# A change to a kernel

A Trainium2 kernel in Tile for eight cores. Each change is traced through the code before it is run; then its result is given, and at the end why.

## The inputs

From the reference program:

~~~python
D_MODEL = 1024
BATCH = 1
SEQ = 1024
DEPTH = 1
ATTN_HEADS = 8
ATTN_HEAD_DIM = 64
ATTN_V_DIM = 2 * ATTN_HEAD_DIM
ATTN_WIDTH = ATTN_HEADS * 2 * ATTN_HEAD_DIM
Q_BLOCK = 128
CONV_WIDTH = 512
CONV_K = 3
POOL_WINDOWS = (2, 4, 8, 16)
POOL_GROUP = 128
POOL_WIDTH = POOL_GROUP * len(POOL_WINDOWS)
N_BRANCH = 3
D_FF = -(-8 * D_MODEL // (3 * 256)) * 256
EPS = 1e-6
OFF_Q = 0
OFF_K = OFF_Q + ATTN_WIDTH
OFF_V = OFF_K + ATTN_WIDTH
OFF_CB = OFF_V + ATTN_WIDTH
OFF_CC = OFF_CB + CONV_WIDTH
OFF_CH = OFF_CC + CONV_WIDTH
OFF_POOL = OFF_CH + CONV_WIDTH
OFF_GATE = OFF_POOL + POOL_WIDTH
IN_COLS = OFF_GATE + N_BRANCH * D_MODEL
kernel_name = "hybrid_diffattn_conv_pool_gated"
_drawn_inputs = setup_float32
def setup_float32(seed: int = 0) -> dict:
    key = jax.random.key(0)
    ks = jax.random.split(key, 24)
    f32 = jnp.float32
    nrm = lambda k, shape, fan_in: jax.random.normal(k, shape, f32) * fan_in ** -0.5
    gain = lambda k, shape: 1.0 + 0.02 * jax.random.normal(k, shape, f32)
    L, D = DEPTH, D_MODEL
    return {
        "x": jax.random.normal(ks[0], (BATCH, SEQ, D), f32),
        "g_pre_mix": gain(ks[1], (L, D)),
        "w_in": nrm(ks[2], (L, D, IN_COLS), D),
        "b_gate": 0.02 * jax.random.normal(ks[3], (L, N_BRANCH * D), f32),
        "lambda_q1": 0.1 * jax.random.normal(ks[4], (L, ATTN_HEAD_DIM), f32),
        "lambda_k1": 0.1 * jax.random.normal(ks[5], (L, ATTN_HEAD_DIM), f32),
        "lambda_q2": 0.1 * jax.random.normal(ks[6], (L, ATTN_HEAD_DIM), f32),
        "lambda_k2": 0.1 * jax.random.normal(ks[7], (L, ATTN_HEAD_DIM), f32),
        "subln_g": gain(ks[8], (L, ATTN_V_DIM)),
        "w_attn_proj": nrm(ks[9], (L, ATTN_WIDTH, D), ATTN_WIDTH),
        "conv_w": nrm(ks[10], (L, CONV_K, CONV_WIDTH), CONV_K),
        "w_conv_proj": nrm(ks[11], (L, CONV_WIDTH, D), CONV_WIDTH),
        "pool_w": nrm(ks[12], (L, len(POOL_WINDOWS), POOL_GROUP, POOL_GROUP), POOL_GROUP),
        "pool_scale": 1.0 + 0.1 * jax.random.normal(ks[13], (L, POOL_WIDTH), f32),
        "w_pool_proj": nrm(ks[14], (L, POOL_WIDTH, D), POOL_WIDTH),
        "w_out": nrm(ks[15], (L, D, D), D),
        "g_post_mix": gain(ks[16], (L, D)),
        "g_pre_ffn": gain(ks[17], (L, D)),
        "w_gate_up": nrm(ks[18], (L, D, 2 * D_FF), D),
        "w_down": nrm(ks[19], (L, D_FF, D), D_FF),
        "g_post_ffn": gain(ks[20], (L, D)),
    }
def setup_float32(seed=0):
    import zlib
    import numpy as np
    out = dict(_drawn_inputs(seed))
    spreads = {}
    factors = {'b_gate': 8.0,
     'lambda_k1': 4.161,
     'lambda_q2': 4.429,
     'subln_g': 6.254,
     'g_post_mix': 3.472,
     'g_pre_ffn': 3.462,
     'g_post_ffn': 18.538,
     'pool_scale': 2.692}
    for name, (base, spread) in spreads.items():
        noise = np.random.default_rng([zlib.crc32(name.encode()), seed]).standard_normal(out[name].shape)
        drawn = base * np.exp(spread * noise) if base else spread * noise
        out[name] = __import__('jax').numpy.asarray(drawn.astype(out[name].dtype))
    for name, factor in factors.items():
        out[name] = (out[name] * factor).astype(out[name].dtype)
    return out
def setup_inputs():
    return {k: jnp.asarray(v).astype(jnp.bfloat16) for k, v in setup_float32(0).items()}
~~~

## The kernel

This version passes the check below. Lines that stand in the diff are not repeated here, as marked.

~~~python
import numpy as np
from concourse import mybir
import concourse.bass as bass
BF = mybir.dt.bfloat16
F32 = mybir.dt.float32
AF = mybir.ActivationFunctionType
ALU = mybir.AluOpType
AX = mybir.AxisListType
ET = mybir.EngineType
G8 = [list(range(8))]
EPS = 1e-6
NEG = -30000.0
OFF_Q, OFF_K, OFF_V = 0, 1024, 2048
# ... lines 14 to 37 stand in the diff
    with (
        tc.sbuf_pool(name="big", bufs=1) as big,
        tc.sbuf_pool(name="mix", bufs=1) as mix,
        tc.sbuf_pool(name="con", bufs=1) as con,
        tc.sbuf_pool(name="tmp", bufs=2) as tmp,
        tc.psum_pool(name="ps", bufs=1) as psp,
    ):
        def bt(shape, dt, name, off):
            return big.tile(shape, dt, name=name, offset=off)
        def mt(shape, dt, name, off, **kw):
            return mix.tile(shape, dt, name=name, offset=off, **kw)
        def ps1(shape=(128, 512), dt=F32):
# ... lines 50 to 56 stand in the diff
        wcp = bt([128, 4, 1024], BF, "wcp", 64 * KB)
        wpp = bt([128, 4, 1024], BF, "wpp", 72 * KB)
        wo = bt([128, 8, 1024], BF, "wo", 80 * KB)
# ... lines 60 to 109 stand in the diff
        sync.dma_start(out=xown[:], in_=x_in[bass.ds(pid * 128, 128), :])
        for nm_, t_ in (("w_attn_proj", wap), ("w_out", wo)):
            for hf_ in range(2):
                sync.dma_start(out=t_[:, hf_ * 4:(hf_ + 1) * 4, :],
# ... lines 114 to 126 stand in the diff
            pool.tensor_tensor(out=dst, in0=dst, in1=mhalf[:], op=ALU.pow)
        cols = con.tile([128, 32], F32, name="cols")
# ... lines 129 to 135 stand in the diff
        gprec = con.tile([128, 8], F32, name="gprec")
        def small_g():
            p = ps1((128, 32), BF)
            pe.transpose(p[:, 0:8], rows[0:8, :], ident[0:8, 0:8])
            dve.tensor_copy(out=gprec[:], in_=p[:, 0:8])
        def small_rest():
            p = ps1((128, 32), BF)
# ... lines 143 to 155 stand in the diff
            dve.tensor_scalar(out=subs[:], in0=cols[:, R_SUB:R_SUB + 1], scalar1=0.8, scalar2=None, op0=ALU.mult)
# ... lines 157 to 182 stand in the diff
        def proj_T(col, h):
            p = ps1()
# ... lines 185 to 196 stand in the diff
                s = 4 * h + j
# ... lines 198 to 244 stand in the diff
        def S(i):
            W = (i + 1) * 128
            if i < 4:
                s = ps2()
                sc = [s[:, 0:W], s[:, 512:512 + W]]
            else:
                sc = [ps2()[:, 0:W] for _ in range(2)]
            for c in range(2):
                for n0 in range(0, W, 512):
                    n = min(512, W - n0)
                    pe.matmul(sc[c][:, n0:n0 + n], qT[c * 64:(c + 1) * 64, i * 128:W], kT[c * 64:(c + 1) * 64, n0:n0 + n],
                              start=True, stop=(n0 + n < W))
            for c in range(2):
                pe.matmul(sc[c][:, i * 128:W], ident[:], maskn[:], start=False, stop=True)
            nm = tmp.tile([128, 2], F32, name="nm")
            ll = tmp.tile([128, 2], F32, name="ll")
            if i < 4:
                dve.tensor_reduce(out=nm[:], in_=s[:].rearrange("p (c w) -> p c w", c=2)[:, :, 0:W], axis=AX.X, op=ALU.max, negate=True)
            Ps = []
            for c in range(2):
                if i >= 4:
                    dve.tensor_reduce(out=nm[:, c:c + 1], in_=sc[c], axis=AX.X, op=ALU.max, negate=True)
                P = big.tile([128, 1024], BF, name=f"P{c}", tag=f"P{c}", offset=(T + 6 + 4 * c) * KB, bufs=2)
                act.activation(out=P[:, :W], in_=sc[c], func=AF.Exp, bias=nm[:, c:c + 1], accum_out=ll[:, c:c + 1])
                Ps.append(P)
            rr = tmp.tile([128, 2], F32, name="rr")
            dve.reciprocal(out=rr[:], in_=ll[:])
            D = tmp.tile([128, 2, 128], BF, name="D")
# ... lines 273 to 296 stand in the diff
            st_[i] = PTt
            for j0 in range(0, i + 1, 4):
                nb = min(4, i + 1 - j0)
                p = ps1()
                for jj in range(nb):
                    for c in range(2):
                        pe.matmul(p[:, jj * 128:(jj + 1) * 128], Ps[c][:, (j0 + jj) * 128:(j0 + jj + 1) * 128], D[:, c, :],
                                  start=(c == 0), stop=(c == 1))
                d = PTt[:, j0:j0 + nb, :].rearrange("p a b -> p (a b)")
                if j0:
                    act.copy(out=d, in_=p[:, :nb * 128])
                else:
                    dve.tensor_copy(out=d, in_=p[:, :nb * 128])
        def PV(i):
            PTt = st_[i]
            o = ps1((128, 128))
            for j in range(i + 1):
                pe.matmul(o[:], PTt[:, j, :], V[:, j, :], start=(j == 0), stop=(j == i))
            oj = tmp.tile([128, 128], F32, name="oj")
            os_ = tmp.tile([128, 1], F32, name="os")
            orr = tmp.tile([128, 1], F32, name="orr")
            act.activation(out=oj[:], in_=o[:], func=AF.Square, accum_out=os_[:])
            rstd_of(orr[:], os_[:], 128)
            y = tmp.tile([128, 128], BF, name="y")
            dve.tensor_scalar(out=y[:], in0=o[:], scalar1=orr[:], scalar2=float(np.sqrt(128.0)), op0=ALU.mult, op1=ALU.mult)
            st_[i] = y
        def Y(i):
# ... lines 324 to 360 stand in the diff
        gus = guf + gul
        wd = [bt([128, 4, 1024], BF, f"wd{k}", (48 + 8 * k) * KB) for k in (2, 3, 0, 1)]
        wd.append(bt([128, 4, 1024], BF, "wd4", 80 * KB))
        wd.append(bt([128, 2, 1024], BF, "wd5", 88 * KB))
# ... lines 365 to 449 stand in the diff
                pgu = []
                for u in range(2):
                    p = ps1()
                    for j in range(nb):
                        for k in range(8):
                            pe.matmul(p[:, j * 128:(j + 1) * 128], gus[b][:, k, u, j * 128:(j + 1) * 128], hT[:, k, :],
                                      start=(k == 0), stop=(k == 7))
                    pgu.append(p)
                n = nb * 128
                t = tmp.tile([128, 512], F32, name="ft", tag="f32s", bufs=2)
                act.activation(out=t[:, :n], in_=pgu[0][:, :n], func=AF.Tanh, scale=0.5)
                t2 = tmp.tile([128, 512], F32, name="ft2", tag="f32s", bufs=2)
# ... lines 462 to 478 stand in the diff
            for n in range(2):
                s = slice(n * 512, (n + 1) * 512)
                dve.scalar_tensor_tensor(out=ob[:, s], in0=fg[:, s], scalar=st[:, 15:16], in1=xm[:, s], op0=ALU.mult, op1=ALU.add)
                inc = cc.remote_dma_broadcast_einops(oall[n][:], ob[:, s], remote_sem=cc.sems[n], repeat="R p c -> S p R c")
                cc.wait_inc(cc.sems[n], inc, acquire=[oall[n][:]])
        for n in range(2):
            sync.dma_start(out=out[0].rearrange("(r p) c -> p r c", p=128)[:, :, n * 512:(n + 1) * 512], in_=oall[n][:])
~~~

## The check

Each version is built for the chip and then run in the instruction-level simulator with its race detector on. The run must end, and the outputs must be finite and agree with the reference within bounds. A version can fail by a data race, a semaphore race, a deadlock, NaN or inf, wrong values, a read of memory that it has not written, or a refusal by the build. The simulator fills memory that was never written with NaN and refuses most reads of bytes that still belong to an earlier tile. Tile gives a tile its slot at its first write; tiles of one tag take their slots in the order in which the code first writes them, while other ready work may be reordered; a deadlock over slots is found when the kernel is built.

## Change 1, to the kernel above

~~~diff
--- before.py
+++ after.py
@@ -14,24 +14,31 @@
 OFF_CB, OFF_CC, OFF_CH, OFF_POOL, OFF_GATE = 3072, 3584, 4096, 4608, 5120
 DFF = 2816
 KB = 1024
+PIECES = ((0, 512), (512, 256), (768, 256))
 def input_shard_spec():
     return {}
-def _pool_table():
-    t = np.zeros((8, 64, 20), np.float32)
+def _bands():
+    bf = mybir.dt.np(BF)
+    t = np.zeros((8, 128, 8, 128), np.float64)
+    a = np.arange(128)
+    dist = a[None, :] - a[:, None]
     for r in range(8):
         w = 2 ** (r // 2 + 1)
-        t[r, :, 0] = float(w >= 4)
-        t[r, :, 1] = float(w >= 8)
-        t[r, :, 2] = float(w >= 16)
-        t[r, :, 3] = 1.0 / w
-        for j in range(16):
-            t[r, :, 4 + j] = w / min(j + 1, w)
-    return t
+        t[r, :, 0] = dist == 1
+        t[r, :, 1] = dist == 2
+        t[r, :, 2] = dist + 128 == 1
+        t[r, :, 3] = dist + 128 == 2
+        t[r, :, 4] = ((dist >= 0) & (dist < w)) / w - (dist == 0)
+        t[r, :, 5] = (dist + 128 < w) / w
+        first = ((dist >= 0) & (dist < w)) / np.minimum(a + 1, w)[None, :] - (dist == 0)
+        t[r, :, 6] = first.astype(bf).astype(np.float64)
+        t[r, :, 7] = first - t[r, :, 6]
+    return t.astype(bf)
 def kernel(tc, ins, outs):
     nc = tc.nc
     out = outs[0]
     sync, act, dve, pool, pe = nc.sync, nc.scalar, nc.vector, nc.gpsimd, nc.tensor
-    ptab = nc.inline_tensor(_pool_table(), name="pool_table")
+    btab = nc.inline_tensor(_bands(), name="band_table")
     w_in = ins["w_in"][0]
     x_in = ins["x"][0]
     pid = sync.partition_id()
@@ -50,7 +57,8 @@
             return psp.tile(list(shape), dt, name="b1", tag="b1", bufs=4)
         def ps2():
             return psp.tile([128, 1024], F32, name="b2", tag="b2", bufs=2)
-        xs = bt([128, 8, 1024], BF, "xs", 0)
+        xsh = [bt([128, 4, 1024], BF, f"xs{h}", 8 * h * KB) for h in range(2)]
+        xs = lambda i: xsh[i // 4][:, i % 4, :]
         xT = bt([128, 8, 1024], BF, "xT", 16 * KB)
         wi = bt([128, 8, 1024], BF, "wi", 32 * KB)
         wap = bt([128, 8, 1024], BF, "wap", 48 * KB)
@@ -60,50 +68,57 @@
         guf = [bt([128, 8, 2, 512], BF, f"gu{b}", (96 + 16 * b) * KB) for b in range(3)]
         T = 144
         def ld_x(i):
-            sync.dma_start(out=xs[:, i, :], in_=x_in[i * 128:(i + 1) * 128, :])
+            sync.dma_start(out=xs(i), in_=x_in[i * 128:(i + 1) * 128, :])
         def ld_w(dst0, n, src0, mul):
             sync.dma_start(
                 out=wi[:, :, dst0:dst0 + n],
                 in_=w_in[:, bass.ds(pid * mul + src0, n)].rearrange("(k p) n -> p k n", p=128),
             )
         rows = con.tile([32, 128], BF, name="rows")
-        R_GPRE, R_GFFN, R_PSC, R_BG, R_SUB, R_CW, R_LAM = 0, 8, 16, 20, 23, 24, 27
+        R_GPRE, R_GFFN, R_PSC, R_BG, R_SUB, R_LAM = 0, 8, 16, 20, 23, 24
         pool.memset(rows[:], 0.0)
         ident = con.tile([128, 128], BF, name="ident")
         maskn = con.tile([128, 128], BF, name="maskn")
         pool.memset(ident[:], 0.0)
         pool.affine_select(out=ident[:], in_=ident[:], compare_op=ALU.not_equal, fill=1.0,
                            base=0, pattern=[[-1, 128]], channel_multiplier=1)
+        ones = con.tile([128, 128], F32, name="ones")
+        pool.memset(ones[:], 1.0)
         mhalf = con.tile([128, 1], F32, name="mhalf")
         pool.memset(mhalf[:], -0.5)
-        ld_x(0)
-        ld_x(1)
-        sync.dma_start(out=rows[R_GPRE:R_GPRE + 8, :], in_=ins["g_pre_mix"][0].rearrange("(c p) -> c p", p=128))
-        ld_x(2)
-        ld_x(3)
+        def row(r, src, n=1, w=128):
+            sync.dma_start(out=rows[r:r + n, 0:w], in_=src)
+        vec = lambda nm: ins[nm][0].rearrange("(c p) -> c p", p=128)
+        row(R_GPRE, vec("g_pre_mix"), 8)
+        for i in range(4):
+            ld_x(i)
         ld_w(0, 128, OFF_Q, 128)
+        row(R_SUB, ins["subln_g"][0:1, :])
         ld_w(128, 128, OFF_K, 128)
+        row(R_LAM, ins["lambda_q1"][0:1, :], 1, 64)
         ld_w(256, 128, OFF_V, 128)
-        sync.dma_start(out=rows[R_PSC:R_PSC + 4, :], in_=ins["pool_scale"][0].rearrange("(c p) -> c p", p=128))
-        sync.dma_start(out=rows[R_BG:R_BG + 3, :], in_=ins["b_gate"][0][bass.ds(pid * 384, 384)].rearrange("(c p) -> c p", p=128))
-        sync.dma_start(out=rows[R_GFFN:R_GFFN + 8, :], in_=ins["g_pre_ffn"][0].rearrange("(c p) -> c p", p=128))
-        sync.dma_start(out=rows[R_SUB:R_SUB + 1, :], in_=ins["subln_g"][0:1, :])
-        sync.dma_start(out=rows[R_CW:R_CW + 3, 0:64], in_=ins["conv_w"][0][:, bass.ds(pid * 64, 64)])
-        for j, n in enumerate(("lambda_q1", "lambda_k1", "lambda_q2", "lambda_k2")):
-            sync.dma_start(out=rows[R_LAM + j:R_LAM + j + 1, 0:64], in_=ins[n][0:1, :])
-        for i in range(4, 8):
+        row(R_LAM + 1, ins["lambda_k1"][0:1, :], 1, 64)
+        ld_w(384, 64, OFF_CB, 64)
+        row(R_LAM + 2, ins["lambda_q2"][0:1, :], 1, 64)
+        ld_w(448, 64, OFF_POOL, 64)
+        row(R_LAM + 3, ins["lambda_k2"][0:1, :], 1, 64)
+        ld_w(512, 64, OFF_CC, 64)
+        row(R_PSC, vec("pool_scale"), 4)
+        ld_w(576, 64, OFF_CH, 64)
+        row(R_BG, ins["b_gate"][0][bass.ds(pid * 384, 384)].rearrange("(c p) -> c p", p=128), 3)
+        ld_x(4)
+        row(R_GFFN, vec("g_pre_ffn"), 8)
+        for i in range(5, 8):
             ld_x(i)
-        ld_w(384, 64, OFF_CB, 64)
-        ld_w(448, 64, OFF_POOL, 64)
-        ld_w(512, 64, OFF_CC, 64)
-        ld_w(576, 64, OFF_CH, 64)
         ld_w(640, 384, OFF_GATE, 384)
-        ptb = con.tile([128, 20], F32, name="ptb")
-        sync.dma_start(out=ptb[64:128, :], in_=ptab[bass.ds(pid, 1), :, :].rearrange("o c n -> (o c) n"))
+        cwb = con.tile([128, 3, 64], BF, name="cwb")
+        sync.dma_start(out=cwb[:], in_=ins["conv_w"][0:1, :, bass.ds(pid * 64, 64)].to_broadcast([128, 3, 64]))
+        bands = mt([128, 8, 128], BF, "bands", 23 * KB)
+        sync.dma_start(out=bands[:], in_=btab[bass.ds(pid, 1), :, :, :].rearrange("o p a b -> (o p) a b"))
         xown = con.tile([128, 1024], BF, name="xown")
         gpm = con.tile([128, 1024], BF, name="gpm")
         gpf = con.tile([128, 1024], BF, name="gpf")
-        poolw = con.tile([128, 4, 128], BF, name="poolw")
+        poolw = mt([128, 4, 128], BF, "poolw", 25 * KB)
         sync.dma_start(out=poolw[:], in_=ins["pool_w"][0].rearrange("g c d -> c g d"))
         sync.dma_start(out=wcp[:], in_=ins["w_conv_proj"][0].rearrange("(k p) n -> p k n", p=128))
         sync.dma_start(out=wpp[:], in_=ins["w_pool_proj"][0].rearrange("(k p) n -> p k n", p=128))
@@ -114,13 +129,15 @@
                                in_=ins[nm_][0][hf_ * 512:(hf_ + 1) * 512, :].rearrange("(k p) n -> p k n", p=128))
         sync.dma_start(out=gpm[:], in_=ins["g_post_mix"][0:1, :].to_broadcast([128, 1024]))
         sync.dma_start(out=gpf[:], in_=ins["g_post_ffn"][0:1, :].to_broadcast([128, 1024]))
+        for t in (gpm, gpf):
+            pool.tensor_scalar(out=t[:], in0=t[:], scalar1=32.0, scalar2=None, op0=ALU.mult)
         wgu = ins["w_gate_up"][0]
         def ld_gu(t, b):
             n = min(512, DFF - b * 512)
             for u in range(2):
                 sync.dma_start(out=t[:, :, u, :n],
                                in_=wgu[:, u * DFF + b * 512:u * DFF + b * 512 + n].rearrange("(k p) n -> p k n", p=128))
-        for b in range(3):
+        for b in range(2):
             ld_gu(guf[b], b)
         def rstd_of(dst, ss, n):
             pool.tensor_scalar(out=dst, in0=ss, scalar1=n * EPS, scalar2=None, op0=ALU.add)
@@ -129,7 +146,6 @@
         gpre = cols[:, R_GPRE:R_GPRE + 8]
         gffn = cols[:, R_GFFN:R_GFFN + 8]
         psc = cols[:, R_PSC:R_PSC + 4]
-        cw = cols[0:64, R_CW:R_CW + 3]
         bgh = con.tile([128, 3], F32, name="bgh")
         subs = con.tile([128, 1], F32, name="subs")
         nlam = con.tile([128, 1], F32, name="nlam")
@@ -143,13 +159,11 @@
             pe.transpose(p[:], rows[:], ident[0:32, 0:32])
             dve.tensor_copy(out=cols[:], in_=p[:])
             lp = con.tile([64, 2], F32, name="lp")
-            ones = con.tile([64, 128], F32, name="ones")
-            pool.memset(ones[:], 1.0)
             for j in range(2):
                 pool.tensor_tensor(out=lp[:, j:j + 1], in0=cols[0:64, R_LAM + 2 * j:R_LAM + 2 * j + 1],
                                    in1=cols[0:64, R_LAM + 2 * j + 1:R_LAM + 2 * j + 2], op=ALU.mult)
             p = ps1((128, 2))
-            pe.matmul(p[:], ones[:], lp[:], start=True, stop=True)
+            pe.matmul(p[:], ones[0:64, :], lp[:], start=True, stop=True)
             lexp = con.tile([128, 2], F32, name="lexp")
             act.activation(out=lexp[:], in_=p[:], func=AF.Exp)
             dve.scalar_tensor_tensor(out=nlam[:], in0=lexp[:, 1:2], scalar=-0.2, in1=lexp[:, 0:1], op0=ALU.add, op1=ALU.subtract)
@@ -157,26 +171,55 @@
             dve.tensor_scalar(out=bgh[:], in0=cols[:, R_BG:R_BG + 3], scalar1=0.5, scalar2=None, op0=ALU.mult)
         xss = con.tile([128, 8], F32, name="xss")
         xr = con.tile([128, 8], F32, name="xr")
-        def xnorm(h):
-            for i in range(4 * h, 4 * h + 4):
-                junk = tmp.tile([128, 1024], BF, name="junk")
-                if i % 2 == 0:
-                    act.activation(out=junk[:], in_=xs[:, i, :], func=AF.Square, accum_out=xss[:, i:i + 1])
-                else:
-                    dve.scalar_tensor_tensor(out=junk[:], in0=xs[:, i, :], scalar=1.0, in1=xs[:, i, :],
-                                             op0=ALU.mult, op1=ALU.mult, accum_out=xss[:, i:i + 1])
-                rstd_of(xr[:, i:i + 1], xss[:, i:i + 1], 1024)
-                dve.tensor_scalar(out=xs[:, i, :], in0=xs[:, i, :], scalar1=xr[:, i:i + 1], scalar2=32.0, op0=ALU.mult, op1=ALU.mult)
-        def xtrans(h):
+        Rb = bt([128, 512], F32, "Rb", 4 * KB)
+        dg = bt([128, 4, 128], F32, "dg", 6 * KB)
+        def fold(lo, n, mul=1.0):
+            for k in range(8):
+                d = wi[:, k, lo:lo + n]
+                dve.tensor_scalar(out=d, in0=d, scalar1=gprec[:, k:k + 1], scalar2=mul, op0=ALU.mult, op1=ALU.mult)
+        def sq(i, eng):
+            junk = tmp.tile([128, 1024], BF, name="junk")
+            if eng is act:
+                act.activation(out=junk[:], in_=xs(i), func=AF.Square, accum_out=xss[:, i:i + 1])
+            else:
+                dve.scalar_tensor_tensor(out=junk[:], in0=xs(i), scalar=1.0, in1=xs(i),
+                                         op0=ALU.mult, op1=ALU.mult, accum_out=xss[:, i:i + 1])
+        def rs4(h):
+            s = slice(4 * h, 4 * h + 4)
+            pool.tensor_scalar(out=xr[:, s], in0=xss[:, s], scalar1=1024 * EPS, scalar2=None, op0=ALU.add)
+            pool.tensor_tensor(out=xr[:, s], in0=xr[:, s], in1=mhalf[:].to_broadcast([128, 4]), op=ALU.pow)
+        def xfirst():
+            for i in range(4):
+                pt = ps1((128, 1024), BF)
+                for c in range(8):
+                    pe.transpose(pt[:, c * 128:(c + 1) * 128], xsh[0][:, i, c * 128:(c + 1) * 128], ident[:])
+                sq(i, act)
+                dve.tensor_copy(out=xT[:, :, i * 128:(i + 1) * 128], in_=pt[:].rearrange("p (a b) -> p a b", a=8))
+            rs4(0)
+            pool.tensor_scalar(out=xr[:, 0:4], in0=xr[:, 0:4], scalar1=32.0, scalar2=None, op0=ALU.mult)
+        def rmm():
+            for i in range(4):
+                dve.tensor_scalar(out=dg[:, i, :], in0=ident[:], scalar1=xr[:, i:i + 1], scalar2=None, op0=ALU.mult)
+            p = ps1()
+            for i in range(4):
+                pe.matmul(p[:, i * 128:(i + 1) * 128], ones[:], dg[:, i, :], start=True, stop=True)
+            act.copy(out=Rb[:], in_=p[:])
+        def xnorm1():
+            for i in range(4, 8):
+                sq(i, act if i % 2 else dve)
+            rs4(1)
+            for i in range(4, 8):
+                dve.tensor_scalar(out=xs(i), in0=xs(i), scalar1=xr[:, i:i + 1], scalar2=32.0, op0=ALU.mult, op1=ALU.mult)
+        def xtrans1():
             for c in range(8):
                 pt = ps1((128, 512), BF)
                 for j in range(4):
-                    pe.transpose(pt[:, j * 128:(j + 1) * 128], xs[:, 4 * h + j, c * 128:(c + 1) * 128], ident[:])
-                d = xT[:, c, h * 512:(h + 1) * 512]
+                    pe.transpose(pt[:, j * 128:(j + 1) * 128], xsh[1][:, j, c * 128:(c + 1) * 128], ident[:])
+                d = xT[:, c, 512:1024]
                 if c % 2:
-                    dve.tensor_scalar(out=d, in0=pt[:], scalar1=gprec[:, c:c + 1], scalar2=None, op0=ALU.mult)
+                    dve.tensor_copy(out=d, in_=pt[:])
                 else:
-                    act.activation(out=d, in_=pt[:], func=AF.Copy, scale=gprec[:, c:c + 1])
+                    act.copy(out=d, in_=pt[:])
         qT = bt([128, 1024], BF, "qT", (T + 0) * KB)
         kT = bt([128, 1024], BF, "kT", (T + 2) * KB)
         V = bt([128, 8, 128], BF, "V", (T + 4) * KB)
@@ -185,12 +228,15 @@
             for k in range(8):
                 pe.matmul(p[:], wi[:, k, col:col + 128], xT[:, k, h * 512:(h + 1) * 512], start=(k == 0), stop=(k == 7))
             return p
-        def q_(h):
-            p = proj_T(0, h)
-            act.activation(out=qT[:, h * 512:(h + 1) * 512], in_=p[:], func=AF.Copy, scale=0.125)
-        def k_(h):
-            p = proj_T(128, h)
-            dve.tensor_copy(out=kT[:, h * 512:(h + 1) * 512], in_=p[:])
+        def qk(h, col, dst):
+            p = proj_T(col, h)
+            d = dst[:, h * 512:(h + 1) * 512]
+            if h == 0:
+                return lambda: dve.tensor_tensor(out=d, in0=p[:], in1=Rb[:], op=ALU.mult)
+            if col:
+                dve.tensor_copy(out=d, in_=p[:])
+            else:
+                act.copy(out=d, in_=p[:])
         def v_(h):
             p = ps1()
             for j in range(4):
@@ -198,47 +244,68 @@
                 for k in range(8):
                     pe.matmul(p[:, j * 128:(j + 1) * 128], xT[:, k, s * 128:(s + 1) * 128], wi[:, k, 256:384],
                               start=(k == 0), stop=(k == 7))
-            act.copy(out=V[:, 4 * h:4 * h + 4, :], in_=p[:].rearrange("p (a b) -> p a b", a=4))
-        cA = bt([128, 1040], F32, "cA", 0)
-        cB = bt([128, 1040], F32, "cB", 4160)
-        cC = bt([128, 1040], F32, "cC", 8320)
-        cps = bt([128, 8, 128], BF, "cps", 12480)
-        U = lambda t, sh: t[64:128, 16 - sh:1040 - sh]
-        L = lambda t, sh=0: t[0:64, 16 - sh:1040 - sh]
-        def cp_a(h):
-            p = proj_T(384, h)
-            act.copy(out=cA[:, 16 + h * 512:16 + (h + 1) * 512], in_=p[:])
-        def cp_b(h):
-            sl = slice(16 + h * 512, 16 + (h + 1) * 512)
-            p = proj_T(512, h)
-            act.copy(out=cB[0:64, sl], in_=p[64:128, :])
-            dve.tensor_tensor(out=cC[0:64, sl], in0=p[0:64, :], in1=cB[0:64, sl], op=ALU.mult)
-        def cp_zero():
-            pool.memset(cA[:, 0:16], 0.0)
-            pool.memset(cB[:, 0:16], 0.0)
-            pool.memset(cC[:, 0:16], 0.0)
-        def conv_ew():
-            dve.tensor_scalar(out=L(cB), in0=L(cC, 2), scalar1=cw[:, 0:1], scalar2=None, op0=ALU.mult)
-            dve.scalar_tensor_tensor(out=L(cB), in0=L(cC, 1), scalar=cw[:, 1:2], in1=L(cB), op0=ALU.mult, op1=ALU.add)
-            dve.scalar_tensor_tensor(out=L(cB), in0=L(cC), scalar=cw[:, 2:3], in1=L(cB), op0=ALU.mult, op1=ALU.add)
-            pool.tensor_tensor(out=cps[0:64].rearrange("p a b -> p (a b)"), in0=L(cB), in1=L(cA), op=ALU.mult)
-        def pool_ew():
-            pool.tensor_tensor(out=U(cB, 0), in0=U(cA, 0), in1=U(cA, 1), op=ALU.add)
-            dve.scalar_tensor_tensor(out=U(cC, 0), in0=U(cB, 2), scalar=ptb[64:128, 0:1], in1=U(cB, 0), op0=ALU.mult, op1=ALU.add)
-            dve.scalar_tensor_tensor(out=U(cB, 0), in0=U(cC, 4), scalar=ptb[64:128, 1:2], in1=U(cC, 0), op0=ALU.mult, op1=ALU.add)
-            dve.scalar_tensor_tensor(out=U(cC, 0), in0=U(cB, 8), scalar=ptb[64:128, 2:3], in1=U(cB, 0), op0=ALU.mult, op1=ALU.add)
-            pool.tensor_tensor(out=cC[64:128, 16:32], in0=cC[64:128, 16:32], in1=ptb[64:128, 4:20], op=ALU.mult)
-            dve.scalar_tensor_tensor(out=cps[64:128].rearrange("p a b -> p (a b)"), in0=U(cC, 0), scalar=ptb[64:128, 3:4],
-                                     in1=U(cA, 0), op0=ALU.mult, op1=ALU.subtract)
+            if h:
+                act.copy(out=V[:, 4:8, :], in_=p[:].rearrange("p (a b) -> p a b", a=4))
+            else:
+                for j in range(4):
+                    act.activation(out=V[:, j, :], in_=p[:, j * 128:(j + 1) * 128], func=AF.Copy, scale=xr[:, j:j + 1])
+        GP = bt([128, 8, 128], BF, "GP", 0)
+        Uc = bt([128, 8, 64], F32, "Uc", 2 * KB)
+        UW = bt([128, 3, 8, 64], BF, "UW", 8 * KB)
+        cps = bt([128, 8, 128], BF, "cps", 11 * KB)
+        def cp(h, b):
+            p = ps1()
+            for j in range(2):
+                s = 4 * h + 2 * b + j
+                for k in range(8):
+                    pe.matmul(p[:, j * 256:(j + 1) * 256], xT[:, k, s * 128:(s + 1) * 128], wi[:, k, 384:640],
+                              start=(k == 0), stop=(k == 7))
+            hc = tmp.tile([128, 2, 64], F32, name="hc")
+            s0 = 4 * h + 2 * b
+            pv = p[:].rearrange("p (a b) -> p a b", a=2)
+            if h:
+                act.copy(out=GP[:, s0:s0 + 2, :], in_=pv[:, :, 0:128])
+                act.copy(out=hc[:], in_=pv[:, :, 192:256])
+                dve.tensor_tensor(out=Uc[:, s0:s0 + 2, :], in0=pv[:, :, 128:192], in1=hc[:], op=ALU.mult)
+            else:
+                for j in range(2):
+                    r = xr[:, s0 + j:s0 + j + 1]
+                    act.activation(out=GP[:, s0 + j, :], in_=pv[:, j, 0:128], func=AF.Copy, scale=r)
+                    act.activation(out=hc[:, j, :], in_=pv[:, j, 192:256], func=AF.Copy, scale=r)
+                for j in range(2):
+                    r = xr[:, s0 + j:s0 + j + 1]
+                    dve.scalar_tensor_tensor(out=Uc[:, s0 + j, :], in0=pv[:, j, 128:192], scalar=r, in1=hc[:, j, :],
+                                             op0=ALU.mult, op1=ALU.mult)
+        def taps():
+            for j in range(3):
+                pool.tensor_tensor(out=UW[:, j], in0=Uc[:], in1=cwb[:, j:j + 1, :].to_broadcast([128, 8, 64]), op=ALU.mult)
+        def convpool():
+            f = lambda t: t.rearrange("p a b -> p (a b)")
+            p = ps1()
+            pe.matmul(p[:], ident[:], f(UW[:, 2]), start=True, stop=False)
+            pe.matmul(p[:], bands[:, 0, :], f(UW[:, 1]), start=False, stop=False)
+            pe.matmul(p[:], bands[:, 1, :], f(UW[:, 0]), start=False, stop=False)
+            pe.matmul(p[:, 64:], bands[:, 2, :], f(UW[:, 1, 0:7]), start=False, stop=False)
+            pe.matmul(p[:, 64:], bands[:, 3, :], f(UW[:, 0, 0:7]), start=False, stop=True)
+            dve.tensor_tensor(out=cps[:, :, 0:64], in0=p[:].rearrange("p (a b) -> p a b", a=8), in1=GP[:, :, 0:64], op=ALU.mult)
+            p = ps1()
+            pe.matmul(p[:, 0:64], bands[:, 6, :], GP[:, 0, 64:128], start=True, stop=False)
+            pe.matmul(p[:, 0:64], bands[:, 7, :], GP[:, 0, 64:128], start=False, stop=True)
+            p3 = p[:].rearrange("p (a b) -> p a b", a=8)
+            pe.matmul(p3[:, 1:8, :], bands[:, 4, :], GP[:, 1:8, 64:128], start=True, stop=False)
+            pe.matmul(p3[:, 1:8, :], bands[:, 5, :], GP[:, 0:7, 64:128], start=False, stop=True)
+            act.copy(out=cps[:, :, 64:128], in_=p3)
         ats = bt([128, 8, 128], BF, "ats", (T + 14) * KB)
         atr = mt([128, 8, 128], BF, "atr", 13 * KB)
-        cpr = mt([128, 8, 128], BF, "cpr", 15 * KB)
+        cpr = mt([128, 2, 512], BF, "cpr", 15 * KB)
         gts = mt([128, 3, 8, 128], BF, "gts", 0)
         gtr = mt([128, 24, 128], BF, "gtr", 17 * KB)
         def gate(h, g):
             p = proj_T(640 + g * 128, h)
             t = tmp.tile([128, 512], F32, name="gt", tag="f32s", bufs=2)
-            act.activation(out=t[:], in_=p[:], func=AF.Tanh, scale=0.5, bias=bgh[:, g:g + 1])
+            if h == 0:
+                dve.tensor_tensor(out=t[:], in0=p[:], in1=Rb[:], op=ALU.mult)
+            act.activation(out=t[:], in_=p[:] if h else t[:], func=AF.Tanh, scale=0.5, bias=bgh[:, g:g + 1])
             dve.tensor_scalar(out=gts[:, g, 4 * h:4 * h + 4, :].rearrange("p a b -> p (a b)"), in0=t[:],
                               scalar1=0.5, scalar2=0.5, op0=ALU.mult, op1=ALU.add)
         st_ = {}
@@ -273,24 +340,6 @@
             dve.tensor_scalar(out=D[:, 0, :], in0=ident[:], scalar1=rr[:, 0:1], scalar2=None, op0=ALU.mult)
             dve.tensor_scalar(out=D[:, 1, :], in0=ident[:], scalar1=rr[:, 1:2], scalar2=nlam[:], op0=ALU.mult, op1=ALU.mult)
             st_[i] = (Ps, D)
-        def PTg(i, j0):
-            Ps, D = st_[i]
-            if j0 == 0:
-                PT = mix.tile([128, 8, 128], BF, name="PT", tag="PT", offset=6 * KB, bufs=2)
-                st_[i] = (Ps, D, PT)
-            else:
-                PT = st_[i][2]
-            nb = min(4, i + 1 - j0)
-            p = ps1()
-            for jj in range(nb):
-                for c in range(2):
-                    pe.matmul(p[:, jj * 128:(jj + 1) * 128], Ps[c][:, (j0 + jj) * 128:(j0 + jj + 1) * 128], D[:, c, :],
-                              start=(c == 0), stop=(c == 1))
-            d = PT[:, j0:j0 + nb, :].rearrange("p a b -> p (a b)")
-            if j0:
-                act.copy(out=d, in_=p[:, :nb * 128])
-            else:
-                dve.tensor_copy(out=d, in_=p[:, :nb * 128])
         def PT(i):
             Ps, D = st_[i]
             PTt = mix.tile([128, 8, 128], BF, name="PT", tag="PT", offset=6 * KB, bufs=2)
@@ -324,37 +373,89 @@
             yt = ps1((128, 128), BF)
             pe.transpose(yt[:], st_[i][:], ident[:])
             act.activation(out=ats[:, i, :], in_=yt[:], func=AF.Copy, scale=subs[:])
+        st = con.tile([128, 16], F32, name="st")
+        cc2 = mt([128, 4, 128], BF, "cc2", 10 * KB)
+        pp2 = mt([128, 4, 128], BF, "pp2", 11 * KB)
+        pq = mt([128, 4, 128], BF, "pq", 12 * KB)
+        v3 = lambda t: t.rearrange("p (a b) -> p a b", b=128)
+        m1 = mt([128, 1024], F32, "m1", 23 * KB)
+        m2 = mt([128, 1024], F32, "m2", 0)
+        mT = mt([128, 8, 128], BF, "mT", 4 * KB)
+        def projD(wt, yt, nk, use):
+            for h in range(2):
+                p = ps1()
+                for d in range(4):
+                    for k in range(nk):
+                        pe.matmul(p[:, d * 128:(d + 1) * 128], wt[:, k, (4 * h + d) * 128:(4 * h + d + 1) * 128], yt[:, k, :],
+                                  start=(k == 0), stop=(k == nk - 1))
+                use(h, p)
+        def cptrans():
+            for dst, lo in ((pp2, 64), (cc2, 0)):
+                p = ps1((128, 512), BF)
+                for j in range(4):
+                    pe.transpose(p[:, j * 128:(j + 1) * 128], cpr[:, lo // 64, j * 128:(j + 1) * 128], ident[:])
+                if lo:
+                    act.copy(out=dst[:].rearrange("p a b -> p (a b)"), in_=p[:])
+                else:
+                    dve.tensor_copy(out=dst[:].rearrange("p a b -> p (a b)"), in_=p[:])
+            p = ps1()
+            for g in range(4):
+                pe.matmul(p[:, g * 128:(g + 1) * 128], poolw[:, g, :], pp2[:, g, :], start=True, stop=True)
+            dve.tensor_tensor(out=pq[:], in0=v3(p[:]), in1=psc.rearrange("p (a o) -> p a o", o=1).to_broadcast([128, 4, 128]), op=ALU.mult)
+        def cproj():
+            def use(h, p):
+                dve.tensor_tensor(out=v3(m1[:])[:, 4 * h:4 * h + 4], in0=v3(p[:]), in1=gtr[:, 8 + 4 * h:12 + 4 * h, :], op=ALU.mult)
+            projD(wcp, cc2, 4, use)
+        def pproj():
+            def use(h, p):
+                sl = slice(512 * h, 512 * h + 512)
+                dve.tensor_tensor(out=v3(m2[:])[:, 4 * h:4 * h + 4], in0=v3(p[:]), in1=gtr[:, 16 + 4 * h:20 + 4 * h, :], op=ALU.mult)
+                pool.tensor_tensor(out=m1[:, sl], in0=m1[:, sl], in1=m2[:, sl], op=ALU.add)
+            projD(wpp, pq, 4, use)
         with tc.collective(replica_groups=G8, shared_outs=[cpr[:], atr[:], gtr[:]], sems=3) as cc:
             with tc.manual_schedule(engines={ET.PE}):
                 small_g()
-                xnorm(0)
-                xtrans(0)
-                q_(0); k_(0); v_(0)
-                small_rest()
-                xnorm(1)
+                xfirst()
+                fold(0, 128, 0.125)
+                fq = qk(0, 0, qT)
+                rmm()
+                fq()
+                fold(128, 128)
+                qk(0, 128, kT)()
+                fold(256, 128)
                 pool.memset(maskn[:], 0.0)
                 pool.affine_select(out=maskn[:], in_=maskn[:], compare_op=ALU.is_ge, fill=NEG,
                                    base=0, pattern=[[-1, 128]], channel_multiplier=1)
                 S(0)
-                xtrans(1)
-                cp_zero()
-                S(1); PT(0); q_(1); PV(0); k_(1)
-                S(2); PT(1); Y(0); v_(1); PV(1)
-                S(3); cp_a(0); PT(2); Y(1); cp_b(0); PV(2)
-                S(4); cp_a(1); PT(3); Y(2); cp_b(1); PV(3)
-                conv_ew()
-                pool_ew()
-                inc = cc.remote_dma_broadcast_einops(cpr[:], cps[:], remote_sem=cc.sems[0], rearrange="R p S c -> S p R c")
+                v_(0)
+                small_rest()
+                S(1)
+                fold(384, 256)
+                PT(0); cp(0, 0)
+                S(2); PV(0); cp(0, 1); PT(1)
+                xnorm1()
+                fold(640, 384)
+                S(3); Y(0); PV(1); gate(0, 0)
+                PT(2); xtrans1(); Y(1); PV(2)
+                qk(1, 0, qT); PT(3); qk(1, 128, kT); Y(2)
+                S(4); PV(3); v_(1)
+                S(5); Y(3); cp(1, 0); PT(4); cp(1, 1); PV(4)
+                taps()
+                S(6); Y(4); gate(0, 1); PT(5); gate(0, 2); PV(5)
+                S(7); Y(5); convpool(); gate(1, 0); PT(6)
+                inc = cc.remote_dma_broadcast_einops(cpr[:].rearrange("p t (r c) -> p t r c", r=8), cps[:].rearrange("p s (t c) -> p s t c", t=2),
+                                                      remote_sem=cc.sems[0], rearrange="R p S t c -> S p t R c")
                 cc.wait_inc(cc.sems[0], inc, acquire=[cpr[:]])
-                gate(0, 0)
-                S(5); PT(4); Y(3); gate(0, 1); PV(4)
-                S(6); gate(0, 2); PT(5); Y(4); gate(1, 0); PV(5)
-                S(7); gate(1, 1); PT(6); Y(5); gate(1, 2); PV(6)
+                gate(1, 1); PV(6)
+                gate(1, 2)
                 inc = cc.remote_dma_broadcast_einops(gtr[:].rearrange("p (r g) c -> p r g c", g=3), gts[:], remote_sem=cc.sems[2], rearrange="R p g S c -> S p R g c")
                 cc.wait_inc(cc.sems[2], inc, acquire=[gtr[:]])
-                PT(7); Y(6); PV(7); Y(7)
+                PT(7); Y(6); cptrans(); PV(7); cproj(); Y(7)
                 inc = cc.remote_dma_broadcast_einops(atr[:], ats[:], remote_sem=cc.sems[1], rearrange="R p S c -> S p R c")
                 cc.wait_inc(cc.sems[1], inc, acquire=[atr[:]])
+                pproj()
+        dve.tensor_copy(out=guf[2][0:1, 0, 0, 0:1], in_=atr[0:1, 0, 0:1])
+        ld_gu(guf[2], 2)
         gul = [bt([128, 8, 2, 512 if b < 2 else 256], BF, f"gu{3 + b}", 16 * b * KB) for b in range(3)]
         for b in range(3):
             ld_gu(gul[b], 3 + b)
@@ -365,85 +466,65 @@
         for k in range(6):
             n = 4 if k < 5 else 2
             sync.dma_start(out=wd[k][:], in_=ins["w_down"][0][k * 512:k * 512 + n * 128, :].rearrange("(k p) n -> p k n", p=128))
-        st = con.tile([128, 16], F32, name="st")
-        sj = tmp.tile([128, 1024], BF, name="junk")
-        act.activation(out=sj[:], in_=xown[:], func=AF.Square, accum_out=st[:, 0:1])
-        for t in (gpm, gpf):
-            pool.tensor_scalar(out=t[:], in0=t[:], scalar1=32.0, scalar2=None, op0=ALU.mult)
-        cc2 = mt([128, 4, 128], BF, "cc2", 10 * KB)
-        pp2 = mt([128, 4, 128], BF, "pp2", 11 * KB)
-        cv = cpr[:].rearrange("p (j e) c -> p j e c", e=2)
-        for e in range(2):
-            pool.tensor_copy(out=pp2[e * 64:(e + 1) * 64], in_=cv[64:128, :, e, :])
-            pool.tensor_copy(out=cc2[e * 64:(e + 1) * 64], in_=cv[0:64, :, e, :])
-        v3 = lambda t: t[:].rearrange("p (a b) -> p a b", a=8)
-        m1 = mt([128, 1024], F32, "m1", 23 * KB)
-        m2 = mt([128, 1024], F32, "m2", 0)
-        mT = mt([128, 8, 128], BF, "mT", 4 * KB)
-        pq = mt([128, 4, 128], BF, "pq", 12 * KB)
-        def projD(wt, yt, nk):
-            p = ps2()
-            for d in range(8):
-                for k in range(nk):
-                    pe.matmul(p[:, d * 128:(d + 1) * 128], wt[:, k, d * 128:(d + 1) * 128], yt[:, k, :],
-                              start=(k == 0), stop=(k == nk - 1))
-            return p
         with tc.manual_schedule(engines={ET.PE}):
-            p = ps1()
-            for g in range(4):
-                pe.matmul(p[:, g * 128:(g + 1) * 128], poolw[:, g, :], pp2[:, g, :], start=True, stop=True)
-            for g in range(4):
-                dve.tensor_scalar(out=pq[:, g, :], in0=p[:, g * 128:(g + 1) * 128], scalar1=psc[:, g:g + 1], scalar2=None, op0=ALU.mult)
-            p = projD(wcp, cc2, 4)
-            dve.tensor_tensor(out=v3(m1), in0=v3(p), in1=gtr[:, 8:16, :], op=ALU.mult)
-            p = projD(wpp, pq, 4)
-            dve.tensor_tensor(out=v3(m2), in0=v3(p), in1=gtr[:, 16:24, :], op=ALU.mult)
-            dve.tensor_tensor(out=m1[:], in0=m1[:], in1=m2[:], op=ALU.add)
-            p = projD(wap, atr, 8)
-            for q in range(4):
-                s = slice(q * 256, (q + 1) * 256)
-                g = slice(2 * q, 2 * q + 2)
-                dve.tensor_tensor(out=v3(m2)[:, g], in0=v3(p)[:, g], in1=gtr[:, g, :], op=ALU.mult)
-                dve.tensor_tensor(out=mT[:, g, :].rearrange("p a b -> p (a b)"), in0=m1[:, s], in1=m2[:, s], op=ALU.add)
-            mx = ps2()
-            mg = mt([128, 1024], F32, "mg", 0)
+            def use(h, p):
+                for q in range(2):
+                    s = slice(512 * h + 256 * q, 512 * h + 256 * q + 256)
+                    g = slice(4 * h + 2 * q, 4 * h + 2 * q + 2)
+                    dve.tensor_tensor(out=v3(m2[:])[:, g], in0=v3(p[:])[:, 2 * q:2 * q + 2], in1=gtr[:, g, :], op=ALU.mult)
+                    dve.tensor_tensor(out=mT[:, g, :].rearrange("p a b -> p (a b)"), in0=m1[:, s], in1=m2[:, s], op=ALU.add)
+            projD(wap, atr, 8, use)
+            sj = tmp.tile([128, 1024], BF, name="junk")
+            act.activation(out=sj[:], in_=xown[:], func=AF.Square, accum_out=st[:, 0:1])
+            mg = mt([128, 1024], BF, "mg", 0)
             xm = mt([128, 1024], F32, "xm", 10 * KB)
-            hn = mt([128, 1024], BF, "hn", 6 * KB)
             hT = mt([128, 8, 128], BF, "hT", 8 * KB)
-            for n in range(2):
-                s = slice(n * 512, (n + 1) * 512)
+            sx = con.tile([128, 3, 4], F32, name="sx")
+            sm = con.tile([128, 4], F32, name="sm")
+            D2 = mt([128, 2, 128], BF, "D2", 6 * KB)
+            for n, (lo, w) in enumerate(PIECES):
+                s = slice(lo, lo + w)
+                p = ps1()
                 for k in range(8):
-                    pe.matmul(mx[:, s], mT[:, k, :], wo[:, k, s], start=(k == 0), stop=(k == 7))
+                    pe.matmul(p[:, :w], mT[:, k, :], wo[:, k, s], start=(k == 0), stop=(k == 7))
                 sj = tmp.tile([128, 512], BF, name="junk")
-                act.activation(out=sj[:], in_=mx[:, s], func=AF.Square, accum_out=st[:, 1 + n:2 + n])
-                dve.tensor_tensor(out=mg[:, s], in0=mx[:, s], in1=gpm[:, s], op=ALU.mult)
+                act.activation(out=sj[:, :w], in_=p[:, :w], func=AF.Square, accum_out=sx[:, 0, n:n + 1])
+                dve.tensor_tensor(out=mg[:, s], in0=p[:, :w], in1=gpm[:, s], op=ALU.mult)
                 sj = tmp.tile([128, 512], BF, name="junk")
-                act.activation(out=sj[:], in_=mg[:, s], func=AF.Square, accum_out=st[:, 3 + n:4 + n])
+                act.activation(out=sj[:, :w], in_=mg[:, s], func=AF.Square, accum_out=sx[:, 1, n:n + 1])
                 sj = tmp.tile([128, 512], BF, name="junk")
-                dve.scalar_tensor_tensor(out=sj[:], in0=mg[:, s], scalar=2.0, in1=xown[:, s], op0=ALU.mult, op1=ALU.mult,
-                                         accum_out=st[:, 5 + n:6 + n])
-            pool.tensor_scalar(out=st[:, 7:8], in0=st[:, 1:2], scalar1=st[:, 2:3], scalar2=1024 * EPS, op0=ALU.add, op1=ALU.add)
-            pool.tensor_tensor(out=st[:, 7:8], in0=st[:, 7:8], in1=mhalf[:], op=ALU.pow)
-            for n in range(2):
-                s = slice(n * 512, (n + 1) * 512)
-                dve.scalar_tensor_tensor(out=xm[:, s], in0=mg[:, s], scalar=st[:, 7:8], in1=xown[:, s], op0=ALU.mult, op1=ALU.add)
-            pool.tensor_tensor(out=st[:, 8:9], in0=st[:, 3:4], in1=st[:, 4:5], op=ALU.add)
-            pool.tensor_tensor(out=st[:, 9:10], in0=st[:, 5:6], in1=st[:, 6:7], op=ALU.add)
-            pool.tensor_scalar(out=st[:, 10:11], in0=st[:, 8:9], scalar1=st[:, 7:8], scalar2=st[:, 9:10], op0=ALU.mult, op1=ALU.add)
-            pool.tensor_scalar(out=st[:, 11:12], in0=st[:, 10:11], scalar1=st[:, 7:8], scalar2=st[:, 0:1], op0=ALU.mult, op1=ALU.add)
-            rstd_of(st[:, 12:13], st[:, 11:12], 1024)
+                dve.scalar_tensor_tensor(out=sj[:, :w], in0=mg[:, s], scalar=2.0, in1=xown[:, s], op0=ALU.mult, op1=ALU.mult,
+                                         accum_out=sx[:, 2, n:n + 1])
+                if n == 1:
+                    for j in range(3):
+                        pool.tensor_scalar(out=sm[:, j:j + 1], in0=sx[:, j, 0:1], scalar1=sx[:, j, 1:2],
+                                           scalar2=0.0 if j else 1024 * EPS, op0=ALU.add, op1=ALU.add)
+                    pool.tensor_scalar(out=st[:, 0:1], in0=st[:, 0:1], scalar1=1024 * EPS, scalar2=None, op0=ALU.add)
+            pool.tensor_tensor(out=st[:, 1:2], in0=sm[:, 0:1], in1=sx[:, 0, 2:3], op=ALU.add)
+            pool.tensor_tensor(out=st[:, 1:2], in0=st[:, 1:2], in1=mhalf[:], op=ALU.pow)
+            dve.tensor_tensor(out=sm[:, 1:3], in0=sm[:, 1:3], in1=sx[:, 1:3, 2], op=ALU.add)
+            r1 = st[:, 1:2]
+            pool.tensor_scalar(out=st[:, 2:3], in0=sm[:, 1:2], scalar1=r1, scalar2=sm[:, 2:3], op0=ALU.mult, op1=ALU.add)
+            pool.tensor_scalar(out=st[:, 3:4], in0=st[:, 2:3], scalar1=r1, scalar2=st[:, 0:1], op0=ALU.mult, op1=ALU.add)
+            pool.tensor_tensor(out=st[:, 4:5], in0=st[:, 3:4], in1=mhalf[:], op=ALU.pow)
+            r2 = st[:, 4:5]
+            dve.tensor_scalar(out=D2[:, 0, :], in0=ident[:], scalar1=r2, scalar2=32.0, op0=ALU.mult, op1=ALU.mult)
+            dve.tensor_scalar(out=D2[:, 1, :], in0=D2[:, 0, :], scalar1=r1, scalar2=None, op0=ALU.mult)
             for q in range(2):
-                s = slice(q * 512, (q + 1) * 512)
-                dve.tensor_scalar(out=hn[:, s], in0=xm[:, s], scalar1=st[:, 12:13], scalar2=32.0, op0=ALU.mult, op1=ALU.mult)
-                pt = ps1((128, 512), BF)
+                pt = ps1()
                 for j in range(4):
-                    pe.transpose(pt[:, j * 128:(j + 1) * 128], hn[:, (4 * q + j) * 128:(4 * q + j + 1) * 128], ident[:])
+                    c = slice((4 * q + j) * 128, (4 * q + j + 1) * 128)
+                    pe.matmul(pt[:, j * 128:(j + 1) * 128], xown[:, c], D2[:, 0, :], start=True, stop=False)
+                    pe.matmul(pt[:, j * 128:(j + 1) * 128], mg[:, c], D2[:, 1, :], start=False, stop=True)
                 for j in range(4):
                     c = 4 * q + j
-                    if j % 2:
+                    if j >= 2:
                         dve.tensor_scalar(out=hT[:, c, :], in0=pt[:, j * 128:(j + 1) * 128], scalar1=gffn[:, c:c + 1], scalar2=None, op0=ALU.mult)
                     else:
                         act.activation(out=hT[:, c, :], in_=pt[:, j * 128:(j + 1) * 128], func=AF.Copy, scale=gffn[:, c:c + 1])
+            for n in range(2):
+                s = slice(n * 512, (n + 1) * 512)
+                dve.scalar_tensor_tensor(out=xm[:, s], in0=mg[:, s], scalar=r1, in1=xown[:, s], op0=ALU.mult, op1=ALU.add)
             hf = mt([128, 22, 128], BF, "hf", 17 * KB)
             for b in range(6):
                 nb = 4 if b < 5 else 2
@@ -462,17 +543,19 @@
                 dve.scalar_tensor_tensor(out=t2[:, :n], in0=t[:, :n], scalar=1.0, in1=pgu[0][:, :n], op0=ALU.add, op1=ALU.mult)
                 dve.scalar_tensor_tensor(out=hf[:, 4 * b:4 * b + nb, :].rearrange("p a b -> p (a b)"), in0=t2[:, :n], scalar=0.5,
                                          in1=pgu[1][:, :n], op0=ALU.mult, op1=ALU.mult)
-            ff = ps2()
             fg = mt([128, 1024], F32, "fg", 0)
             ob = mt([128, 1024], BF, "ob", 4 * KB)
-            for n in range(2):
-                s = slice(n * 512, (n + 1) * 512)
+            for n, (lo, w) in enumerate(PIECES):
+                s = slice(lo, lo + w)
+                p = ps1()
                 for f in range(22):
-                    pe.matmul(ff[:, s], hf[:, f, :], wd[f // 4][:, f % 4, s], start=(f == 0), stop=(f == 21))
+                    pe.matmul(p[:, :w], hf[:, f, :], wd[f // 4][:, f % 4, s], start=(f == 0), stop=(f == 21))
                 sj = tmp.tile([128, 512], BF, name="junk")
-                act.activation(out=sj[:], in_=ff[:, s], func=AF.Square, accum_out=st[:, 13 + n:14 + n])
-                dve.tensor_tensor(out=fg[:, s], in0=ff[:, s], in1=gpf[:, s], op=ALU.mult)
-        pool.tensor_scalar(out=st[:, 15:16], in0=st[:, 13:14], scalar1=st[:, 14:15], scalar2=1024 * EPS, op0=ALU.add, op1=ALU.add)
+                act.activation(out=sj[:, :w], in_=p[:, :w], func=AF.Square, accum_out=st[:, 5 + n:6 + n])
+                dve.tensor_tensor(out=fg[:, s], in0=p[:, :w], in1=gpf[:, s], op=ALU.mult)
+                if n == 1:
+                    pool.tensor_scalar(out=st[:, 8:9], in0=st[:, 5:6], scalar1=st[:, 6:7], scalar2=1024 * EPS, op0=ALU.add, op1=ALU.add)
+        pool.tensor_tensor(out=st[:, 15:16], in0=st[:, 8:9], in1=st[:, 7:8], op=ALU.add)
         pool.tensor_tensor(out=st[:, 15:16], in0=st[:, 15:16], in1=mhalf[:], op=ALU.pow)
         oall = [bt([128, 8, 512], BF, f"oall{n}", (96 + 8 * n) * KB) for n in range(2)]
         with tc.collective(replica_groups=G8, shared_outs=[oall[0][:], oall[1][:]], sems=2) as cc:
~~~

### Trace

1. Hunks in order.
 - Tables: `_bands()` (8,128,8,128) bf16 replaces the pool table.
 - `xs` is split into `xsh[0]` (0–8 KB) and `xsh[1]` (8–16 KB).
 - Loads: reordered; lambda rows move to 24–27; `cwb`, `bands` (mix 23 KB) and `poolw` (mix 25 KB) are new; `guf[2]` is loaded later.
 - `small_rest` uses a shared `ones`.
 - Input norm: `fold`, `sq`, `rs4`, `xfirst`, `rmm`, `xnorm1`, `xtrans1`; `Rb` at 4 KB, `dg` at 6 KB.
 - Projections: `qk`, `v_`, `cp`, `taps`, `convpool`; `GP`, `Uc`, `UW`, `cps` in 0–13 KB; `cpr` becomes [128,2,512]; `gate` multiplies by `Rb`.
 - `PTg` is removed; `projD` is moved and rewritten; `cptrans`, `cproj`, `pproj` are added.
 - The call order inside the collective is rewritten.
 - Tail: one-bank `PIECES`, `mg` bf16, `D2`, new columns of `st`, `sx`, `sm`.

2. Bands. `matmul` gives lhsT.T @ rhs, as the Trainium skill states on its TensorE page. `dist[k,m] = m-k`, so band 0 selects u[m-1] and band 1 selects u[m-2]. Band 2 is nonzero only at k=127, m=0, and band 3 at k=126, m=0 and k=127, m=1: the previous block. `f(UW[:, 1, 0:7])` is 448 columns, the width of `p[:, 64:]`. For pooling, 1/w and 1/w-1 are exact in bf16 up to w=16, and the first block is split into bands 6 and 7. The arithmetic holds.

3. PSUM groups in `convpool`. The second bank gets a closed group on columns 0–63, then a `start=True` on columns 64–511. Does that clear destroy the first group? The PSUM page of the Trainium skill says the first flag clears bits over the bank, not data, and nothing accumulates into columns 0–63 afterwards. Closed.

4. Overlays in `big`. `Rb`, `dg`, `GP` and `Uc` lie in 0–8 KB, under `xsh[0]`; its last readers are the transposes and `sq(i, act)` in `xfirst`, ahead of the first `dg` write. `UW` (8–11 KB) and `cps` (11–13 KB) lie under `xsh[1]`, last read in `xtrans1()`, ahead of `taps()`. `gul[0]` covers 0–16 KB and is written after the collective block. No reader of an old tile is traced after its replacement's first write here.

5. Overlays in `mix`. `m1` (23–27 KB) covers `bands` and `poolw`. Their last readers are `convpool()` and the `poolw` matmuls in `cptrans()`; `m1` is first written in `cproj()`, later. `m2` (0–4 KB) covers `gts`, read by the gate broadcast; Tile's release of `gts` includes that DMA as an accessor. `cc2`, `pp2`, `pq` (10–13 KB) sit past the two `PT` slots (6–10 KB).

6. Space. `big` ends at 160 KB and `mix` at 27 KB: 191488 bytes. `con`: `rows`, `ident`, `maskn` 768, `ones` 512, `cwb` 384, `xown`/`gpm`/`gpf` 6144, `cols` 128, remaining small tiles 264: 8200. `tmp`, one set: `junk` 2048, `f32s` 2048, `D` 512, `oj` 512, `hc` 512, `y` 256, small 32 = 5920; two sets 11840. The sum is 211528, against about 208 KiB; the 32-byte padding still fits. PSUM is 4×1 + 2×2 = 8 banks.

7. First-half normalisation. `xfirst` transposes raw x, and `xr[:, 0:4]` gets the factor 32. `rmm` yields `Rb[m,n] = sum_k 1·dg[k,n] = xr` at position n. `qk(0, ...)` multiplies by `Rb`; `v_(0)` and `cp(0, b)` use `xr` per partition, where the positions are. The folds cover columns 0–128, 128–256, 256–384, 384–640, 640–1024, each ahead of its first projection. The query factor 0.125 is folded once. Values agree.

8. New call order, first trips:
 `small_g()`, `xfirst()`, `fold(0, 128, 0.125)`, `fq = qk(0, 0, qT)`, `rmm()`, `fq()`, `fold(128, 128)`, `qk(0, 128, kT)()`, `fold(256, 128)`, mask, `S(0)`, `v_(0)`, `small_rest()`, `S(1)`.
 The held `p` of `fq` occupies one of four `b1` slots while `rmm` takes another, so no slot cycle arises there.
 The old order had `small_rest()` ahead of `S(0)`; the new one has it two calls after. Does `S(0)` read anything that `small_rest` writes?

9. Inside `S(i)`, after the exponentials: `dve.tensor_scalar(out=D[:, 1, :], in0=ident[:], scalar1=rr[:, 1:2], scalar2=nlam[:], op0=ALU.mult, op1=ALU.mult)`. This sits in the body of `S`, ahead of `st_[i] = (Ps, D)`; it is not deferred to `PT`. So `S(0)` reads `nlam[:]`, 128 partitions by 4 bytes.
 The only write of `nlam` is in `small_rest`: `dve.scalar_tensor_tensor(out=nlam[:], in0=lexp[:, 1:2], scalar=-0.2, ...)`. `nlam = con.tile([128, 1], F32, name="nlam")` writes nothing, no memset touches it, and `small_g()` writes only `gprec`.

10. Could scheduling repair this by running the `nlam` write first? Tile takes its dependencies from traced access order. The read in `S(0)` is traced first, so the later write is a write after read and is held behind it. `manual_schedule(engines={ET.PE})` fixes only the PE order and adds no edge from `small_rest` to `S(0)`. Tile also gives a slot at first write, and at this read `nlam` has had none. The read is of never-written memory on every schedule.
 If it reached the simulator as plain bytes, the scalar would be NaN, making `D[:, 1, :]` NaN, then `PT(0)` and `ats` block 0. The first event is still the read itself.

11. Other early reads. `subs` is read in `Y(0)` and `bgh` in `gate(0, 0)`, both after `small_rest()`. `gprec` comes from `small_g()`, ahead of all folds. `maskn` is written ahead of `S(0)`. `Rb` is written in `rmm()` ahead of `fq()`. Only `nlam` is out of order.

12. Attention slots. `P0`/`P1` have two slots: `S(2)` follows `PT(0)`, `S(3)` follows `PT(1)`, `S(4)` follows `PT(2)`, `S(7)` follows `PT(5)`. The `PT` tag: `PT(2)` follows `PV(0)`, `PT(7)` follows `PV(5)`. No cycle appears.

13. Exchange. `cps` as `p s t c` goes to `cpr` as `p t r c`; channel r·64+c matches the 64-column shard, and transposing 128-wide slices gives the (k p) order of `wcp`. `gtr` rows 8–15 and 16–23 are branches 1 and 2. The reads in `cptrans()` and `cproj()` follow their `wait_inc` with `acquire`.

14. Tail. `guf[2]` gets a one-element DVE write, then the DMA over it, a tracked write after write. `st[:, 5:8]` takes three pieces, and `st[:, 8:9]` plus `st[:, 7:8]` sums them. `xm` (10–14 KB) follows the last `atr` read. Nothing else fails.

15. Weighing. One fault is certain: `S(0)` reads `nlam` before `small_rest()` writes it, early and on every schedule. NaN would only be its consequence. The forecast is a read of memory never written.

Verdict before the run: it reads memory that it has not written, or goes out of bounds (chance of passing: 3 in 100).

### Result

The version read memory that it had not written, or went out of bounds.

~~~text
concourse.bass_interp.WorkerFailure: Worker process crashed during simulation: 1 (exit code 1), 2 (exit code 1), 3 (exit code 1), 4 (exit code 1), 5 (exit code 1), 6 (exit code 1), 7 (exit code 1), 8 (exit code 1)
Worker 1 raised RuntimeError: Attempt to read data for sbuf tensor nlam_186 (id: 31) accessed memory that's uninitialized
(The other workers' errors are in this exception's `raised`, and on stderr.)
~~~

## Trying a fix

Steps 9 and 10 found this fault: the message's `nlam_186` is the tile `nlam`, read as `scalar2=nlam[:]` in `S(0)`, two calls ahead of `small_rest()`, its only writer. The repair must trace that write first; moving the call keeps every other reordering and covers every `S`.

~~~diff
--- before.py
+++ after.py
@@ -427,7 +427,7 @@
                 pool.affine_select(out=maskn[:], in_=maskn[:], compare_op=ALU.is_ge, fill=NEG,
                                    base=0, pattern=[[-1, 128]], channel_multiplier=1)
+                small_rest()
                 S(0)
                 v_(0)
-                small_rest()
                 S(1)
                 fold(384, 256)
~~~

`nlam` is then written before every `S` call reads it, and `subs` and `bgh` stay early. The two `b1` tiles of `small_rest` come after `fq()` and the key projection have been traced, so none of the four slots is held by a tile whose reader comes later. No tile or space is added. The first read stopped the run early, so a fault in `convpool`, the exchange or the tail may still be hidden; that is the larger risk. Chance of passing: 82 in 100.

The patched version passed the check.

The run confirms that tracing `small_rest()` ahead of `S(0)` removes the fault and that no later part of the change fails the check; the patched version was not run on a chip. The patch cures the fault. It gives up part of the reordering: on PE, `S(0)` and `v_(0)` now stand behind the transpose of `rows` and so behind its loads. The order `v_(0)`, `small_rest()`, `S(0)` would leave `v_(0)` ahead.

## Why change 1 failed

The check's own rule decides the case: a version can fail by a read of memory that it has not written, and the read of `nlam` here is refused. Tile takes its dependencies from the traced order, so a write traced after a read can only be held behind it. In the starting kernel the call of `small_rest()` ahead of `S(0)` protected the same line of `S`.

A chip would be harmed too (not run): the code orders the read of `nlam` before its write, so `S(0)` would use whatever the slot held. That scalar goes into `D[:, 1, :]`, then `PT(0)`, `PV(0)` and `ats` block 0, with the wrong weight on the second softmax.

The trace in hindsight. Step 9 decided it, and step 10 rightly ruled out a scheduling rescue. Step 4 is right about the overlays it lists, but its closing sentence, "No reader of an old tile is traced after its replacement's first write here", is false for `big` as a whole: `wd[2]` and `wd[3]` (48–64 KB) lie over `wap`, `wd[4]` and `wd[5]` (80–92 KB) lie over `wo`, and the loads of `wd` are traced ahead of `projD(wap, atr, 8, use)` and of the `wo` matmuls. This is no fault: Tile makes the first write of an overlapping tile wait for the last use of the tiles written earlier on its bytes. The starting kernel has the same order and passes. Step 1 calls `poolw` new, but the change only moves it from `con` to `mix`; nothing turns on that. The result answers the question of step 8 with yes, and the patched version shows that the later overlays and slots build and run in the simulator.

To carry over. When a call that prepares constants is moved later in a hand-ordered sequence, list every tile it writes and look for reads of each inside the helpers now called before it, not only in the lines moved.
